# A change to a kernel

A Trainium2 kernel in Tile. Each change is traced through the code before it is run; then its result is given, and at the end why.

## The inputs

From the reference program:

~~~python
D_MODEL = 1024
BATCH = 1
SEQ = 1024
DEPTH = 1
HEAD_DIM = 64
HEADS_PER_GROUP = 8
DILATED_GROUPS = ((128, 1), (512, 4), (2048, 16))
N_GROUPS = len(DILATED_GROUPS)
N_ATTN_HEADS = N_GROUPS * HEADS_PER_GROUP
ATTN_W = N_ATTN_HEADS * HEAD_DIM
ATTN_OUT_W = HEADS_PER_GROUP * HEAD_DIM
BLOCK = 128
REL_BUCKETS = 32
REL_MAX_DISTANCE = 2048
CONV_CHANNELS = D_MODEL
CONV_WIDTH = 31
FFN_HIDDEN = -(-8 * D_MODEL // (3 * 256)) * 256
IN_W = 3 * ATTN_W + 2 * CONV_CHANNELS + 2 * D_MODEL
RMS_EPS = 1e-6
LN_EPS = 1e-5
NEG_INF = -1e30
kernel_name = "hybrid_dilated_attn_conformer_conv_gated_block"
_drawn_inputs = setup_inputs
def setup_inputs(seed: int = 0) -> dict:
    key = jax.random.key(seed)
    ks = jax.random.split(key, 20)
    f32 = jnp.float32
    def nrm(k, shape, scale):
        return jax.random.normal(k, shape, f32) * scale
    def gain(k, shape):
        return 1.0 + 0.05 * jax.random.normal(k, shape, f32)
    return {
        "x": jax.random.normal(ks[0], (BATCH, SEQ, D_MODEL), f32),
        "rel_bias_table": nrm(ks[1], (REL_BUCKETS, N_ATTN_HEADS), 0.2),
        "g_pre_mix": gain(ks[2], (DEPTH, D_MODEL)),
        "w_in": nrm(ks[3], (DEPTH, D_MODEL, IN_W), D_MODEL ** -0.5),
        "b_glu": nrm(ks[4], (DEPTH, 2 * CONV_CHANNELS), 0.02),
        "w_dw": nrm(ks[5], (DEPTH, CONV_WIDTH, CONV_CHANNELS), CONV_WIDTH ** -0.5),
        "b_dw": nrm(ks[6], (DEPTH, CONV_CHANNELS), 0.02),
        "g_conv_ln": gain(ks[7], (DEPTH, CONV_CHANNELS)),
        "b_conv_ln": nrm(ks[8], (DEPTH, CONV_CHANNELS), 0.02),
        "w_conv_out": nrm(ks[9], (DEPTH, CONV_CHANNELS, D_MODEL), CONV_CHANNELS ** -0.5),
        "b_conv_out": nrm(ks[10], (DEPTH, D_MODEL), 0.02),
        "w_attn_out": nrm(ks[11], (DEPTH, ATTN_OUT_W, D_MODEL), ATTN_OUT_W ** -0.5),
        "w_mix_out": nrm(ks[12], (DEPTH, D_MODEL, D_MODEL), D_MODEL ** -0.5),
        "g_post_mix": gain(ks[13], (DEPTH, D_MODEL)),
        "g_pre_ffn": gain(ks[14], (DEPTH, D_MODEL)),
        "w_ffn_in": nrm(ks[15], (DEPTH, D_MODEL, 2 * FFN_HIDDEN), D_MODEL ** -0.5),
        "w_ffn_out": nrm(ks[16], (DEPTH, FFN_HIDDEN, D_MODEL), FFN_HIDDEN ** -0.5),
        "g_post_ffn": gain(ks[17], (DEPTH, D_MODEL)),
    }
def setup_inputs(seed=0):
    import zlib
    import numpy as np
    out = dict(_drawn_inputs(seed))
    spreads = {}
    factors = {'b_glu': 3.046, 'b_conv_ln': 3.637}
    for name, (base, spread) in spreads.items():
        noise = np.random.default_rng([zlib.crc32(name.encode()), seed]).standard_normal(out[name].shape)
        drawn = base * np.exp(spread * noise) if base else spread * noise
        out[name] = __import__('jax').numpy.asarray(drawn.astype(out[name].dtype))
    for name, factor in factors.items():
        out[name] = (out[name] * factor).astype(out[name].dtype)
    return out
~~~

## The kernel

This version passes the check below. Parts that the changes do not touch are left out, as marked.

~~~python
from contextlib import ExitStack
from collections import deque
import math
import concourse.bass as bass
import concourse.tile as tile
from concourse import mybir
from concourse._compat import with_exitstack
F32 = mybir.dt.float32
F32R = mybir.dt.float32r
F16 = mybir.dt.float16
BF16 = mybir.dt.bfloat16
I32 = mybir.dt.int32
AF = mybir.ActivationFunctionType
OP = mybir.AluOpType
AX = mybir.AxisListType
T = 1024
D = 1024
KT = 8
H = 512
FF = 2816
FT = FF // 128
# ... lines 22 to 26 left out
ROOT = 1 / 32
# ... lines 28 to 31 left out
TINY, W_TOP, H_TOP, A_TOP = 2.0 ** -60, 2.0 ** -13, 256.0, 2.0 ** -13
# ... lines 33 to 36 left out
PLAIN = 2
# ... lines 38 to 45 left out
def f(ap):
    return ap if ap.dtype == F16 else ap.bitcast(F32)
class Build:
    def __init__(self, ctx, tc, aps):
        self.tc, self.nc = tc, tc.nc
        self.__dict__.update(aps)
        self.small = ctx.enter_context(tc.tile_pool(name="small", bufs=1))
# ... lines 53 to 59 left out
        self.jobs, self.sent, self.queued = [], 0, 0
        self.f16, self.pre, self.planned, self.scale, self.peak = set(), set(), set(), {}, {}
        self.wsplit = self.nc.vector
    def slot(self, dt=F32, shape=None):
        self.uid += 1
        return self.pool.tile(shape or [128, 1024], dt, tag="b", bufs=NSLOT, name=f"b{self.uid}")
# ... lines 66 to 68 left out
    def half(self, dt=F32, shape=None):
        self.uid += 1
        return self.pool.tile(shape or [128, 512], dt, tag="c", bufs=NHALF, name=f"c{self.uid}")
# ... lines 72 to 79 left out
    def bank(self, tag="g"):
        self.uid += 1
        return self.psum.tile([128, 512], F32, tag=tag, bufs=self.tags[tag], name=f"p{self.uid}")
    def tiny(self, n, tag, bufs, dt=F32):
        self.uid += 1
        return self.small.tile([128, n], dt, tag=tag, bufs=bufs, name=f"{tag}{self.uid}")
    def power(self, dst, src):
        self.nc.vector.tensor_scalar(dst.bitcast(I32), src.bitcast(I32), 0x7F800000, None, op0=OP.bitwise_and)
    def peaks(self, i):
        nc = self.nc
        m = self.tiny(2, "pk", 4)
# ... lines 91 to 97 stand in the diff
        if n == 2:
            self.nc.scalar.activation(p, m[:, 0:1], AF.Identity, bias=m[:, 1:2])
        else:
            self.nc.scalar.copy(p, m[:, 0:1])
        return p
    def bound(self, a, p):
        nc = self.nc
        ps = self.bank(self.stag)
        nc.tensor.matmul(ps[:, 0:1], self.ones16, p, start=True, stop=True)
# ... lines 107 to 112 stand in the diff
        a, w, u = t[:, 0:1], t[:, 1:2], t[:, 2:5]
        self.bound(a, self.peak.pop(i))
        nc.vector.reciprocal(w, a)
        nc.vector.tensor_scalar(u, self.unscale[i >= self.fi0], a, None, op0=OP.mult)
# ... lines 117 to 122 stand in the diff
    def input_scales(self):
        nc = self.nc
# ... lines 125 to 139 stand in the diff
            g = self.small.tile([128, 8], F32, name=f"hg{e}")
            nc.vector.tensor_scalar(g, self.col8(c), t[:, 1:2], None, op0=OP.mult)
            self.gain.append(g)
            self.unscale.append(t[:, 2:5])
            self.top.append(t[:, 1:2])
    def early_scales(self, groups):
        nc = self.nc
        m = self.small.tile([128, 24], F32, name="em")
        t = self.small.tile([128, 5], F32, name="cs")
        self.conv_bias = self.small.tile([128, 8], F32, name="cb")
        for c, x, k in ((0, C_GLN, 32), (1, C_BLN, 1)):
            nc.scalar.activation(self.junk[:, :8], self.col8(x), AF.Square, scale=k * A_TOP, accum_out=m[:, c:c + 1])
        pa = self.total(m[:, 0:2], 2)
        yield 6
        self.bound(t[:, 0:1], pa)
        nc.vector.reciprocal(t[:, 1:2], t[:, 0:1])
        yield 2
        todo = [(e, j) for e, jobs in enumerate(groups) for j in jobs]
        x, ends = None, {len(jobs) + 2 + sum(len(y) for y in groups[:e]): e for e, jobs in enumerate(groups)}
        for n in range(2, len(todo) + 3):
            if x is not None:
                nc.scalar.activation(self.junk, x, AF.Square, scale=W_TOP, accum_out=m[:, n - 1:n])
            x = None
            if n < len(todo) + 2:
                x = self.slot()
                nc.sync.dma_start(x, self.jobs[todo[n - 2][1]][0])
            yield 3
            if n in ends:
                jobs = groups[ends[n]]
                r = self.tiny(1, "er", 2)
                nc.vector.tensor_reduce(r, m[:, n - len(jobs):n], AX.X, OP.add)
                yield 1
                p = self.total(r, 1)
                yield 6
                u = self.small.tile([128, 5], F32, name=f"es{ends[n]}")
                self.bound(u[:, 0:1], p)
                nc.vector.reciprocal(u[:, 1:2], u[:, 0:1])
                nc.vector.tensor_scalar(u[:, 2:5], self.unscale[0], u[:, 0:1], None, op0=OP.mult)
                for j in jobs:
# ... lines 179 to 183 left out
        nc.vector.tensor_scalar(self.conv_bias, self.col8(C_BCO), t[:, 1:2], w, op0=OP.mult, op1=OP.mult)
        nc.vector.tensor_scalar(self.vun, self.scale[groups[0][0]][1], 1 / (KEEP * P_TOP), None, op0=OP.mult)
        self.act_scale, self.conv_un = t[:, 1:2], t[:, 4:5]
    stag = "s"
    def col8(self, c):
        return self.par[:, c:c + 8]
    def bg(self, g):
        e = [g, 0]
        self.gens.append(e)
        return e
    ticks, conv_sums = 0, False
    def later(self, n, step):
        self.plan.setdefault(self.ticks + n, []).append(step)
    def tick(self):
        self.ticks += 1
        for step in self.plan.pop(self.ticks, ()):
# ... lines 200 to 202 left out
        for e in list(self.gens):
            if e[1] > 0:
                e[1] -= 1
                continue
# ... lines 207 to 211 left out
    def beat(self):
        if self.fine is None:
            return
        self.credit += self.RATE
        while self.credit >= 1 and self.fine is not None:
            self.credit -= 1
            if next(self.fine, self) is self:
                self.fine = None
    T, sums = None, None
    def first_sums(self, e):
        while self.T is None:
# ... lines 223 to 235 left out
    def load_ahead(self, i):
        while self.sent < min(len(self.jobs), i + 1):
            j = self.sent
            src, n, kind = self.jobs[j]
            self.raw[j] = self.ring() if kind == "row1" else self.slot()
            self.nc.sync.dma_start(self.raw[j][:, :n], src)
            self.sent += 1
    def part(self, i, c):
        nc = self.nc
        n = self.jobs[i][1]
# ... lines 246 to 250 left out
        if i in self.f16:
            self.scaled_parts(hi[:, s], lo[:, s], r[:, s], self.scale[i][0])
# ... lines 253 to 260 left out
    def scaled_parts(self, hi, lo, x, w):
        self.nc.scalar.activation(hi, x, AF.Copy, scale=w)
        self.nc.vector.scalar_tensor_tensor(lo, x, w, hi, op0=OP.mult, op1=OP.subtract)
# ... lines 264 to 272 left out
    def quarters(self, i, c):
# ... lines 274 to 279 left out
        half = i in self.f16
        sw = None if not half or i in self.pre else self.scale[i][0]
# ... lines 282 to 327 left out
    def weights(self, i):
# ... lines 329 to 340 left out
        return self.hl.pop(i)
    def ready(self, jobs, load, peaks, scales, parts):
        i = jobs[-1]
        if load is not None:
            self.later(load, lambda: self.load_ahead(i))
        if i not in self.f16:
            self.later(parts[0], lambda: self.queue_split(i))
            return
        self.planned.update(jobs)
        if i not in self.early:
            self.later(peaks, lambda: self.peaks(i))
            self.later(scales, lambda: self.scales(i))
        if self.jobs[i][2] == "row2":
            todo = [lambda c=c: self.prescale(i, c) for c in range(2 if i in self.pre else 0)]
            todo += [lambda c=c: self.quarters(i, c) for c in range(3)]
        else:
            todo = [lambda j=j, c=c: self.part(j, c) for j in jobs for c in range(2)]
        for k, x in zip(parts, todo, strict=True):
            self.later(k, x)
    def timed(self, now, then, after):
# ... lines 361 to 364 left out
        if after:
            self.later(14, lambda: self.load_ahead(after[-1]))
        return [self.hl.pop(i) for i in now]
    def pair(self, i):
        J = self.jobs
# ... lines 370 to 374 left out
        if n < len(J) and J[n][2] == "row1":
# ... lines 376 to 380 left out
            todo += [(k, lambda c=c: self.quarters(n + 1, c)) for c, k in enumerate(PC)]
            if self.conv_sums:
                todo.append((22, self.channel_sum))
            self.queued = n + 2
        elif n < len(J):
            self.ready((n, n + 1), 2, 9, 18, (20, 22, 24, 26))
            self.later(16, lambda: self.load_ahead(n + 3))
        for k, s in todo:
            self.plan.setdefault(t + k, []).append(s)
        return self.hl[i]
    def unit(self, w, rhs, nk):
        nc = self.nc
        ps = self.bank()
        hi, lo = w
        for kt in range(nk):
# ... lines 396 to 408 left out
        for kt in range(4):
# ... lines 410 to 415 left out
    def winograd(self, W, T, f11, f12, f21, f22):
        nc = self.nc
        X, Z = self.bank(), self.bank()
        x1, x2, v1 = self.half(), self.half(), self.half()
        self.prod(X, W["A11"], T["B11"], True, False)
        nc.scalar.copy(x1, X)
        self.prod(Z, W["A12"], T["B21"], True, True)
        rest = f11(Z, x1)
        Z = x1 = None
        self.prod(X, W["S2"], T["T2"], False, False)
        nc.scalar.copy(x2, X)
        V = self.bank()
# ... lines 428 to 435 left out
        self.prod(X, W["S3"], T["T3"], False, False)
        rest = f22(X, v1)
        v1 = None
        self.prod(V, W["S4"], T["B22"], False, True)
        if rest:
            rest()
        rest = f12(V, x2)
        V = x2 = None
        self.prod(X, W["A22"], T["T4"], False, True)
# ... lines 445 to 456 stand in the diff
            t1 = self.half()
            nc.vector.tensor_tensor(t1, b11, b12, op=OP.subtract)
            nc.vector.scalar_tensor_tensor(b11, t1, -1.0, b22, op0=OP.mult, op1=OP.subtract)
            keep("T1", t1)
            yield 1
            keep("T2", b11)
            yield 3
# ... lines 464 to 469 stand in the diff
            keep("T3", b22)
            yield 1
            keep("T4", b21)
            yield 0
    def rstd(self, acc, n, eps_col, gap=3):
        nc = self.nc
        nt = n // 128
        ps = self.bank("s")
# ... lines 478 to 480 left out
        st = self.tiny(8, "st", 2)
        rs = self.tiny(8, "rs", 2)
        nc.scalar.activation(st[:, :nt], ps[:, :nt], AF.Sqrt, bias=eps_col)
        nc.vector.reciprocal(rs[:, :nt], st[:, :nt])
# ... lines 485 to 490 left out
        for b in range(0, nt, 4):
            pb = self.bank("s")
            for t in range(b, min(nt, b + 4)):
                nc.tensor.transpose(pb[:, (t - b) * 128:(t - b + 1) * 128],
                                    rs[:, t:t + 1].to_broadcast([128, 128]), self.ident)
            out.append(pb)
        return out
    def consts(self):
        nc = self.nc
        self.ident = self.small.tile([128, 128], F32, name="ident")
        nc.gpsimd.dma_start(self.ident, self.p_ident)
        tab = self.small.tile([33, 24], F32, name="tab")
# ... lines 503 to 505 left out
        self.mean_col = self.small.tile([128, 1], F32, name="mean_col")
        nc.vector.memset(self.mean_col, 1.0 / D)
        self.junk = self.small.tile([128, 1024], BF16, name="junk")
        self.ones16 = self.small.tile([128, 128], BF16, name="ones16")
        nc.vector.memset(self.ones16, 1.0)
        self.eps_rms = self.small.tile([128, 1], F32, name="eps_rms")
        nc.vector.memset(self.eps_rms, RMS_EPS)
        self.eps_ln = self.small.tile([128, 1], F32, name="eps_ln")
        nc.vector.memset(self.eps_ln, LN_EPS)
        warm = self.tiny(1, "warm", 1)
        nc.scalar.activation(warm, self.eps_ln, AF.Square)
    def col(self, c):
        return self.par[:, c:c + 1]
    def bias_lines(self):
# ... lines 520 to 527 left out
        for g in range(3):
            oh, nxt = nxt, load(g + 1) if g < 2 else None
            ps = self.bank()
# ... lines 531 to 540 left out
            self.rep.append(rep)
            yield 14
    def bias_tile(self, g, hp):
        nc = self.nc
        bt = self.tiny(512, "bt", 2)
# ... lines 546 to 551 left out
    def start(self, jobs):
        nc = self.nc
        n = len(jobs)
        xs = [self.slot() for _ in range(KT)]
        for i in jobs:
            self.raw[i] = self.slot()
        self.sent = self.queued = jobs[-1] + 1
        self.gains = self.small.tile([128, 8], F32, name="gains")
        nc.scalar.dma_start(self.gains, self.p_par[:, C_PRE:C_PRE + 8])
        w = [(self.raw[i], self.jobs[i][0]) for i in jobs]
# ... lines 562 to 571 left out
        for kt in range(2, KT):
            nc.sync.dma_start(xs[kt], self.xT[kt])
        self.par = self.small.tile([128, NPAR], F32, name="par")
        nc.gpsimd.dma_start(self.par, self.p_par)
        banks = [[self.bank() for _ in range(2)] for _ in range(n)]
        W = [(self.slot(F32R), self.slot(F32R)) for _ in range(n)]
        self.hH, self.hL, acc = [], [], None
        def weight_parts(i, kt):
            s = slice(kt * 128, (kt + 2) * 128)
            wh, wl = W[i]
            nc.scalar.copy(wh[:, s], self.raw[jobs[i]][:, s])
            nc.vector.tensor_tensor(wl[:, s], self.raw[jobs[i]][:, s], f(wh[:, s]), op=OP.subtract)
# ... lines 584 to 590 left out
        for kt in range(KT):
# ... lines 592 to 613 left out
        for kt in range(KT):
# ... lines 615 to 632 left out
        for hf in range(2):
# ... lines 634 to 640 left out
        for kt in range(KT + 1):
# ... lines 642 to 656 left out
    def gate_out(self, j, sg, hf, ps, raw, un=1.0):
# ... lines 658 to 662 left out
        nc.scalar.activation(s, ps, AF.Sigmoid, bias=self.col(C_BG + j), scale=un)
    def glu_out(self, j, sg, hf, ps, raw, un=None):
# ... lines 665 to 680 left out
        for hf in range(2):
# ... lines 682 to 686 left out
        for hf in range(2):
# ... lines 688 to 705 left out
    def conv(self):
# ... lines 707 to 718 left out
        nxt, src = fetch(0), None
        yield 0
        for b in range(8):
# ... lines 722 to 726 left out
            src = src or phases(nxt)
# ... lines 728 to 748 left out
            src = ahead
# ... lines 750 to 777 left out
    def glu_pair(self, j, job):
# ... lines 779 to 781 left out
        sw, un, neg, _ = self.scale[job]
# ... lines 783 to 915 left out
    def values(self, g, hp):
        x = self.slot(F16, [128, 2 * T])
        d = x.rearrange("p (u e) -> p u e", u=8)
        src = self.d_v[g, hp]
# ... lines 920 to 963 left out
    def attention(self):
        live, s, total = {}, 0, 96
# ... lines 966 to 1014 left out
    def att_s(self, a, p, V, u):
        nc = self.nc
        g, hp, ops, bt, st = p
        if g == 0:
            blocks = [u - 1, u] if u else [u]
        elif g == 1:
            blocks = [u - 1, u] if u % 2 else [u]
        else:
            blocks = [u]
        n = 128 * len(blocks)
        q, k = slice(u * 128, (u + 1) * 128), slice(blocks[0] * 128, blocks[0] * 128 + n)
        ps = self.bank("s")
# ... lines 1027 to 1046 left out
    def tokens_out(self, g, dst, src):
# ... lines 1048 to 1050 left out
        else:
            d = dst.rearrange("(b p c) e -> b p c e", b=2, c=4)
            for b in range(2):
                self.nc.gpsimd.dma_start(d[b], src[:, b::2, :])
    def att_t(self, a):
        nc = self.nc
        nb = len(a["blocks"])
        ps = self.bank("t")
        for hh in range(2):
            for kb in range(nb):
                i = hh * nb + kb
                nc.tensor.transpose(ps[:, i * 128:(i + 1) * 128],
                                    a["sp"][:, hh * 256 + kb * 128:hh * 256 + (kb + 1) * 128], self.ident)
# ... lines 1064 to 1069 left out
    def att_l(self, a):
        hi, lo = a["pt"]
        ps = a.pop("ps")
        n = 2 * len(a["blocks"]) * 128
        self.nc.vector.scalar_tensor_tensor(lo[:, :n], ps[:, :n], P_TOP, hi[:, :n], op0=OP.mult, op1=OP.subtract)
    def att_p(self, a):
        nc = self.nc
        g, hp, u, nb = a["g"], a["hp"], a["u"], len(a["blocks"])
        if u % 4 == 0:
            self.ob = self.bank("o")
        ps = self.ob
        hi, lo = a["pt"]
        for hh in range(2):
            y = ps[:, u % 4 * 128 + hh * 64:u % 4 * 128 + hh * 64 + 64]
            for i, kb in enumerate(a["blocks"]):
# ... lines 1085 to 1096 left out
        if u == 7:
            if g < 2:
                self.tokens_out(g, self.d_att[g, hp], self.O.rearrange("p (u e) -> p u e", u=8))
            else:
                self.merges.append(self.bg(self.merge(hp, a["p"][4], self.O)))
            self.O = None
    def merge(self, hp, st, last):
# ... lines 1104 to 1110 left out
        t = self.tiny(96, "mrg", 2)
# ... lines 1112 to 1114 left out
        nc.vector.tensor_reduce(m, low.rearrange("p g u e -> p u e g"), AX.X, OP.min)
        nc.vector.tensor_tensor(w, low, m.unsqueeze(1).to_broadcast([128, 3, 8, 2]), op=OP.subtract)
# ... lines 1117 to 1119 left out
        nc.vector.tensor_reduce(m, tot.rearrange("p g u e -> p u e g"), AX.X, OP.add)
        nc.vector.reciprocal(r, m)
        x = t[:, 16:32]
        nc.vector.tensor_scalar(x, x, self.vun, None, op0=OP.mult)
        nc.vector.tensor_tensor(w, w, r.unsqueeze(1).to_broadcast([128, 3, 8, 2]), op=OP.mult)
        for g in range(3):
            y = O[g].rearrange("p (u h c) -> p u h c", u=8, h=2)
            a = w[:, g].unsqueeze(3).to_broadcast([128, 8, 2, 64])
# ... lines 1128 to 1139 left out
        for h in range(2):
            ps = self.bank("t")
            for i in range(4):
                u = h * 4 + i
                nc.tensor.transpose(ps[:, i * 128:(i + 1) * 128], O[0][:, u * 128:(u + 1) * 128], self.ident)
# ... lines 1145 to 1147 left out
            if hp > 1:
                nc.vector.tensor_tensor(lo.rearrange("p (m u) -> p u m", u=8)[:, h * 4:h * 4 + 4], y, f(a),
                                        op=OP.subtract)
# ... lines 1151 to 1161 left out
            self.OT[hp] = self.both(x)
            x = None
    spare = None
    def packed(self):
        if self.spare is None:
            x = self.slot(F16, [128, 2 * T])
            self.spare = x[:, T:]
# ... lines 1169 to 1179 stand in the diff
    def conv_norm(self):
        nc = self.nc
        ones = self.ones
        mean = self.slot()
        A = []
        def load():
            A.append(self.slot())
# ... lines 1187 to 1190 left out
        for hf in range(2):
            s = slice(hf * H, (hf + 1) * H)
            ps = self.bank("s")
# ... lines 1194 to 1198 left out
        for b in range(10):
            if b < 4:
                load()
            if b < 8:
                nc.vector.tensor_tensor(A[b], A[b], mean, op=OP.subtract)
            if 0 < b < 9:
                q.append(self.slot())
                nc.scalar.activation(q[-1], A[b - 1], AF.Square)
            if b > 2:
                p = q.pop(0)
# ... lines 1209 to 1213 left out
        pb = yield from self.rstd(q[0], T, self.eps_ln, 8)
        rs = self.slot()
        for hf in range(2):
# ... lines 1217 to 1219 left out
        for b in range(9):
            if b < 8:
                nc.vector.tensor_tensor(A[b], A[b], rs, op=OP.mult)
            if b:
# ... lines 1224 to 1227 left out
                act.append(o)
# ... lines 1229 to 1233 left out
        for b in range(8):
            o = act.pop(0)
            hi, lo = self.two(T)
            for hf in range(2):
                s = slice(hf * H, (hf + 1) * H)
                self.scaled_parts(hi[:, s], lo[:, s], o[:, s], self.act_scale)
                yield 3
            self.cop.append((hi, lo))
            o = None
    def rstd_rows(self, m, e):
        nc = self.nc
        v = self.tiny(4, "rr", 4)
# ... lines 1246 to 1248 left out
        nc.vector.reciprocal(r, t)
# ... lines 1250 to 1253 left out
    def residual(self, banks, x, gain, out, gap=0):
        nc = self.nc
        ss = self.tiny(4, "ss", 4)
        for nh in range(2):
            nc.scalar.activation(out[:, nh * H:(nh + 1) * H], banks[nh], AF.Square, scale=ROOT, accum_out=ss[:, nh:nh + 1])
# ... lines 1259 to 1262 left out
        for nh in range(2):
            s = slice(nh * H, (nh + 1) * H)
            nc.vector.scalar_tensor_tensor(out[:, s], banks[nh], r, gain[:, s], op0=OP.mult, op1=OP.mult)
# ... lines 1266 to 1270 left out
    def mix_norm(self, tt, banks, x):
        nc = self.nc
        x2 = self.ring()
        yield from self.residual(banks, x, self.g_mix, x2)
# ... lines 1275 to 1277 left out
        ss = self.tiny(4, "ss", 4)
        nc.scalar.activation(hn, x2, AF.Square, scale=ROOT, accum_out=ss[:, 0:1])
        r = self.rstd_rows(ss[:, 0:1], self.eps_rms)
        nc.scalar.activation(hn, x2, AF.Copy, scale=r)
        self.hn[tt // 4].append(hn)
        if tt % 4 == 3:
            yield 8
            op, y = [], None
            for kt in range(8):
                ps = self.bank("s")
                for i in range(4):
                    nc.tensor.transpose(ps[:, i * 128:(i + 1) * 128], self.hn[tt // 4][i][:, kt * 128:(kt + 1) * 128], self.ident)
                if y is not None:
                    op.append(self.split(y, H, F16))
# ... lines 1292 to 1304 left out
def build(ctx, tc, aps):
    B = Build(ctx, tc, aps)
# ... lines 1307 to 1309 left out
    def job(src, n=1024, kind=""):
# ... lines 1311 to 1331 left out
    B.fi0 = fi[0][0]
    B.f16 = {*range(glu_jobs[3][0], ao[0]), *range(B.fi0, len(J))}
    B.early = [i for p in vj.values() for i in p] + co
    B.pre = {*range(glu_pairs[0] - 1, min(vj[0, 0]))}
    B.d_conv = [B.dram.tile([128, 1024], F32, name=f"dconv{b}") for b in range(8)]
    B.d_ga = [B.dram.tile([128, 1024], F32, name=f"dga{b}") for b in range(8)]
    B.d_u = [B.dram.tile([128, 1024], F32, name=f"du{b}") for b in range(8)]
    B.d_qk = {(g, hp): [B.dram.tile([256, 1024], F16, name=f"d{n}{g}{hp}") for n in "kq"]
              for g in range(3) for hp in range(4)}
    B.d_gc = [B.dram.tile([128, 1024], F32, name=f"dgc{b}") for b in range(8)]
    B.d_x2 = [B.dram.tile([128, 1024], F32, name=f"dx2{t}") for t in range(8)]
    B.d_q = {n: [B.dram.tile([128, H], F32, name=f"dq{n}_{p}") for p in range(FT // 2)]
             for n in ("A11", "A12", "A22", "S1", "S2", "S3", "S4")}
    B.d_att = {(g, hp): B.dram.tile([T, 128], F32, name=f"datt{g}{hp}") for g in range(2) for hp in range(4)}
    B.d_v = {(g, hp): B.dram.tile([T, 256], F16, name=f"dv{g}{hp}") for g in range(3) for hp in range(4)}
    B.d_ot = [B.dram.tile([128, 1024], F32, name=f"dot{p}") for p in range(2)]
    B.d_st = {(g, hp): B.dram.tile([T, 4], F32, name=f"dst{g}{hp}") for g in range(2) for hp in range(4)}
    def u_out(j, x):
        nc.sync.dma_start(B.d_u[j], x)
        B.un = j + 1
    B.vn, B.un = 0, 0
    j0 = (glu_jobs[0][0], glu_jobs[0][1], glu_jobs[1][0])
    B.banks(g=6, s=2)
    banks = B.start(j0)
    sgs = [B.slot(), B.slot()]
    for hf in range(2):
        B.gate_out(0, sgs[0], hf, banks[0][hf], True)
    for hf in range(2):
        B.glu_out(0, sgs[0], hf, banks[1][hf], True)
    u_out(0, sgs[0])
    for hf in range(2):
        B.gate_out(1, sgs[1], hf, banks[2][hf], True)
    banks = None
    B.stag = "g"
    B.banks(g=5, cv=3)
# ... lines 1367 to 1372 left out
    B.hH, B.hL = B.new
    xs = [[x[:, hf * H:(hf + 1) * H] for x in B.xs] for hf in range(2)]
    B.new = B.xs = B.rs = None
    h = [[(x[:, hf * H:(hf + 1) * H], y[:, hf * H:(hf + 1) * H]) for x, y in zip(B.hH, B.hL)] for hf in range(2)]
    qs = B.bg(B.quarter_sums(xs, (h[0][:4], h[0][4:], h[1][4:]), F16))
# ... lines 1378 to 1389 left out
        for hf in range(2):
# ... lines 1391 to 1404 left out
        B.wsplit = nc.gpsimd
        B.conv_sums = True
        B.bg(conv)
    B.summed = beside
    B.PIECE = 4
# ... lines 1410 to 1415 left out
    B.CONV = (1, 1, 1, 0, 1)
# ... lines 1417 to 1420 left out
    B.T = None
    B.wsplit = nc.vector
    B.PIECE = 4
    for _ in conv:
        pass
    B.gens = [e for e in B.gens if e[0] is not conv]
    B.conv_sums = False
    while B.to_sum:
        B.channel_sum()
    assert bl not in B.gens and es not in B.gens
    B.banks(g=2, s=2, t=2, o=2)
    B.bank("s")
    B.stag = "s"
    B.OT, B.merges = {}, []
# ... lines 1435 to 1437 left out
    for i, (g, hg) in enumerate(vj):
# ... lines 1439 to 1442 left out
        elif i == 4:
            assert cn not in B.gens
            B.later(20, lambda: B.load_ahead(co[0]))
    B.RATE = RU
    B.PIECE = 3
    for n in range(LATE):
        plain_gate(8 - LATE - EARLY + n, late[n], False)
    B.hH = B.hL = None
# ... lines 1451 to 1456 left out
    ws = {}
    for n, hf in [(0, 0), (1, 0), (0, 1), (1, 1)] + [(n, hf) for n in range(2, 8) for hf in range(2)]:
        if hf == 0:
            ws[n] = B.weights(co[n])
            mg[n] = nxt
            nxt = gate_load(B.d_gc[n + 1]) if n < 7 else (gate_load(B.d_ga[0]), gate_load(B.d_gc[0]))
        if B.tags["g"] == 2 and B.fine is None and not any(e in B.gens for e in B.merges):
            B.banks(g=6, s=2)
        if n == 4 and hf == 0:
            op = B.bg(B.out_parts())
        s = slice(hf * H, (hf + 1) * H)
        ps = B.unit(ws[n], lambda kt: tuple(x[:, s] for x in B.cop[kt]), KT)
# ... lines 1469 to 1472 left out
        if hf:
            B.later(9, lambda n=n: nc.sync.dma_start(B.d_gc[n], mg.pop(n)))
            c = None
            del ws[n]
    B.finish(op)
    B.cop = None
    assert B.fine is None
# ... lines 1480 to 1482 left out
        B.banks(g=6, s=2)
    mop = [[None] * 8, [None] * 8]
    rest = lambda: None
    B.PIECE = 1
    B.wsplit = nc.gpsimd
    for n in range(8):
        B.ahead = int(n >= 5)
        w = B.weights(ao[n])
        (c, y), nxt = nxt, (gate_load(B.d_ga[n + 1]), gate_load(B.d_gc[n + 1])) if n < 7 else None
        for hf in range(2):
# ... lines 1493 to 1500 left out
            rest = lambda x=x, c=c[:, s]: nc.vector.tensor_tensor(x[:, H:], c, f(x[:, :H]), op=OP.subtract)
    y = None
    rest()
    B.OT = None
    W = [B.weights(mx[0])]
    B.g_mix = B.row_gain(aps["g_mix_row"])
    B.stag = "s"
    B.hn, B.h2, B.h2f = [[], []], [None, None], [[], []]
    norms = []
    def load_x(tt):
        x = (B.half(), B.half())
        for nh in range(2):
            nc.sync.dma_start(x[nh], aps["x"][tt * 128:(tt + 1) * 128, nh * H:(nh + 1) * H])
        return x
    B.PIECE = 2
    xt = {0: load_x(0), 1: load_x(1)}
    singles = [i for p in fi[:PLAIN] for i in p]
    B.later(1, lambda: B.load_ahead(mx[-1]))
    for e, i in enumerate(singles):
        B.ready((i,), 6 + e, 17 + 2 * e, 35 + 6 * e, (84 + 6 * e, 87 + 6 * e))
    for tiles in ((0, 1), (2,), (3,), (4,), (5,), (6,), (7,)):
        banks = {tt: (B.bank(), B.bank()) for tt in tiles}
        for kt in range(KT):
            if len(W) == kt:
                B.ahead = int(kt < KT - 2)
                W.append(B.weights(mx[kt]))
            for tt in tiles:
                m = mop[tt // 4]
                o = (tt % 4) * 128
                for st, wt, a, b in ((m[kt][:, o:o + 128], W[kt][0], 1, 0), (m[kt][:, o:o + 128], W[kt][1], 0, 0),
                                     (m[kt][:, H + o:H + o + 128], W[kt][0], 0, 1)):
                    for nh in range(2):
                        nc.tensor.matmul(banks[tt][nh], st, wt[:, nh * H:(nh + 1) * H], start=bool(kt == 0 and a),
                                         stop=bool(kt == KT - 1 and b))
# ... lines 1535 to 1538 left out
        B.PIECE = 3
        m = None
        for tt in tiles:
            if tt % 4 == 3:
                mop[tt // 4] = None
            if tt < 6:
                xt[tt + 2] = load_x(tt + 2)
            for e in norms[:-1]:
                B.finish(e)
            norms.append(B.bg(B.mix_norm(tt, banks[tt], xt.pop(tt))))
    for e in norms[:-1]:
# ... lines 1550 to 1555 stand in the diff
        sub = nc.vector.tensor_tensor
        if a12 is None and a22 is None:
            s3 = B.half()
            sub(s3, a11, a21, op=OP.subtract)
            spill(p, "A11", a11)
            spill(p, "S3", s3)
        elif a12 is None:
# ... lines 1563 to 1565 left out
            sub(a11, a21, a11, op=OP.subtract)
            spill(p, "S2", a11)
        else:
            spill(p, "A12", a12)
            s4 = B.half()
            sub(s4, a12, a11, op=OP.subtract)
            spill(p, "S4", s4)
    def ffn_half(j, hf, W):
        o = B.half()
        ps = B.unit(W[0], B.rhs(B.h2[hf]), KT)
        nc.scalar.activation(o, ps, AF.Silu, scale=B.scale[fi[j][0]][1])
        ps = B.unit(W[1], B.rhs(B.h2[hf]), KT)
        nc.vector.scalar_tensor_tensor(o, ps, B.scale[fi[j][1]][1], o, op0=OP.mult, op1=OP.mult)
        held[j, hf] = o
    B.wsplit = nc.vector
    Ws, i = [], fi[PLAIN][1]
    B.ready((i - 1, i), 1, 12, 22, (24, 26, 30))
    B.later(46, lambda: B.load_ahead(i + 2))
    B.later(58, lambda: B.peaks(i + 2))
    for j in range(PLAIN):
        Ws.append((B.weights(fi[j][0]), B.weights(fi[j][1])))
        ffn_half(j, 0, Ws[j])
# ... lines 1588 to 1594 stand in the diff
        Ws[j] = None
    B.summed = lambda: None
# ... lines 1597 to 1603 stand in the diff
                sums(p, q[0], None, q[1], q[3])
                q[1] = q[3] = None
# ... lines 1606 to 1613 stand in the diff
    Wo, al, ws, T2, T3 = {}, {}, {}, {}, {}
    L, R = slice(0, H), slice(H, T)
    def w_load(p, r, c):
        if (p, r) not in Wo:
            Wo[p, r] = B.slot()
        s = (L, R)[c]
        nc.sync.dma_start(Wo[p, r][:, s], wo[2 * p + r][:, s])
    def a_load(k):
        if k < 7 * NP:
            x = B.half()
            nc.sync.dma_start(x, B.d_q[ORDER[k // NP][0]][k % NP])
            al[k] = x
    extra = [(p, 0, 1) for p in range(NP)] + [(p, 1, 1) for p in range(NP)]
    def loads(k):
# ... lines 1628 to 1630 left out
        while extra and (22 - len(extra)) * 30 <= 22 * (k - LEAD + 1):
            w_load(*extra.pop(0))
# ... lines 1633 to 1636 left out
    def splits(k):
        if k >= 7 * NP:
            return
        sub = nc.vector.tensor_tensor
        i, p = divmod(k, NP)
        name = ORDER[i][1]
        x = {"B11": (0, L), "T1": (0, L), "B21": (1, L), "B22": (1, R)}.get(name)
# ... lines 1644 to 1651 stand in the diff
        elif name == "T1":
            sub(t2(p), Wo[p, 1][:, L], t2(p), op=OP.subtract)
        elif name == "B22":
            x = Wo.pop((p, 0))
            sub(x[:, R], Wo.pop((p, 1))[:, R], x[:, R], op=OP.subtract)
            T3[p] = x[:, R]
        elif name == "T3":
            del T3[p]
        elif name == "T4" and p % 2:
            T2[p // 2] = None
    LEAD, AHEAD = 5, 3
    def first():
        yield 14
# ... lines 1665 to 1672 stand in the diff
            nc.vector.tensor_tensor(x, z, x, op=OP.add)
            s[0] = x
            return lambda: nc.scalar.activation(x, x, AF.Silu, scale=un)
        def f22(x, v):
            nc.vector.tensor_tensor(v, x, v, op=OP.add)
            s[1] = v
        def f12(z, x):
            nc.vector.tensor_tensor(x, z, x, op=OP.add)
# ... lines 1681 to 1686 stand in the diff
                    held[1] = x
# ... lines 1688 to 1693 stand in the diff
            else:
                held[0] = s[0]
# ... lines 1696 to 1707 stand in the diff
    C = [[B.slot() for _ in range(4)], []]
# ... lines 1709 to 1715 stand in the diff
        x2 = X2[h * 4 + t]
        square(h, t, c, src)
        o = C[h][t]
        nc.vector.tensor_tensor(o[:, s], src, gain[:, s], op=OP.mult)
        yield gap
        r = B.rstd_rows(SS[h][t][:, c:c + 1], SS[h][t][:, 2:3])
        yield gap
        for s in (L, R):
            nc.vector.scalar_tensor_tensor(o[:, s], o[:, s], r, x2[:, s], op0=OP.mult, op1=OP.add)
            nc.sync.dma_start(aps["out"][(h * 4 + t) * 128:(h * 4 + t + 1) * 128, s], o[:, s])
            yield gap
        C[h][t] = X2[h * 4 + t] = None
    X2, bg = {}, []
# ... lines 1729 to 1731 left out
    def snap(dst, banks):
        for t in range(4):
            nc.scalar.copy(dst[t], banks[t])
    def left0():
        for t in range(4):
# ... lines 1737 to 1740 left out
            nc.vector.tensor_scalar(SS[0][t][:, 2:3], SS[0][t][:, 0:1], RMS_EPS, None, op0=OP.add)
            nc.vector.tensor_tensor(o, o, gain[:, L], op=OP.mult)
            yield 2
    def right1():
        for t in range(4):
            c = C[1][t][:, R]
            square(1, t, 1, c)
            nc.vector.tensor_tensor(c, c, gain[:, R], op=OP.mult)
            nc.vector.tensor_scalar(SS[1][t][:, 2:3], SS[1][t][:, 1:2], RMS_EPS, None, op0=OP.add)
            yield 2
    def half0():
        for t in range(4):
# ... lines 1753 to 1755 left out
            yield from out_norm(0, t, (1, c), 1)
    X, Y = [B.bank("x") for _ in range(4)], None
    for i in range(7):
        if i == 1 or i == 3:
            Y = [B.bank("y") for _ in range(4)]
        acc = Y if i in (1, 3, 4) else X
        outer = i == 6
        def mm(t, k, first, last):
            a, w = al[k], ws[k]
# ... lines 1765 to 1769 left out
        for p in range(n):
            k = i * NP + p
            loads(k + LEAD)
            for t in range(4):
                mm(t, k, p == 0 and i in (0, 1, 3), p == NP - 1)
                if t == 0:
                    splits(k + AHEAD)
# ... lines 1777 to 1782 stand in the diff
            snap([c[:, R] for c in C[0]], X)
        elif i == 3:
            C[1] = [B.slot() for _ in range(4)]
            snap([c[:, R] for c in C[1]], Y)
            for t in range(4):
                x2_load(t)
        elif i == 4:
            bg.append(B.bg(half0()))
        elif i == 5:
            for t in range(4):
                x2_load(4 + t)
                c = C[1][t][:, R]
                nc.vector.tensor_tensor(c, X[t], c, op=OP.add)
            bg.append(B.bg(right1()))
    for t in range(4):
# ... lines 1798 to 1802 left out
        bg.append(B.bg(out_norm(1, t, (0, X[t]), 0)))
    al.clear()
    ws.clear()
    while any(e in B.gens for e in bg):
        B.tick()
    B.pctx.close()
    assert not B.gens, B.gens
    assert B.sent == len(J) and not B.pieces and not B.hl
# ... lines 1811 to 1816 left out
def kernel(**inputs):
    import numpy as np
    import concourse.bacc as bacc
    from concourse.bass_utils import run_bass_kernel_spmd
# ... lines 1821 to 1826 left out
    cols = np.concatenate([w_in[:, 0:3072], w_in[:, 4608:8704]], axis=1)
# ... lines 1828 to 1831 left out
    bg = g["b_glu"][0]
    par = np.concatenate([pc(g["g_pre_mix"][0]), pc(bg[:1024]), pc(bg[1024:]), dw, pc(g["b_dw"][0]),
                          pc(g["g_conv_ln"][0]), pc(g["b_conv_ln"][0]), pc(g["b_conv_out"][0]),
                          pc(g["g_post_mix"][0]), pc(g["g_pre_ffn"][0]), pc(g["g_post_ffn"][0])], axis=1)
    assert par.shape == (128, NPAR)
    off = 255 - np.arange(384)
    onehot = np.zeros((3, 33, 384), np.float32)
    for i, dil in enumerate(DILS):
# ... lines 1840 to 1845 left out
    arrays = {
        "xT": A(g["x"][0].T).reshape(8, 128, 1024),
        "w_in": tiles(cols, 8),
# ... lines 1849 to 1856 left out
        "w_fo": A(g["w_ffn_out"][0]).reshape(FT, 128, 1024),
# ... lines 1858 to 1863 left out
    aps = {n: nc.dram_tensor(n, a.shape, mybir.dt.from_np(a.dtype), kind="ExternalInput").ap()
           for n, a in arrays.items()}
    aps["out"] = nc.dram_tensor("out", (1024, 1024), F32, kind="ExternalOutput").ap()
    with tile.TileContext(nc) as tc:
        with_exitstack(build)(tc, aps)
    r = run_bass_kernel_spmd(nc, [arrays], core_ids=[0])
    return r.results[0]["out"][None]
~~~

## The check

Each version is built for the chip and then run in the instruction-level simulator with its race detector on. The run must end, and the outputs must be finite and agree with the reference within bounds. A version can fail by a data race, a semaphore race, a deadlock, NaN or inf, wrong values, a read of memory that it has not written, or a refusal by the build. The simulator fills memory that was never written with NaN and refuses most reads of bytes that still belong to an earlier tile. Tile gives a tile its slot at its first write; tiles of one tag take their slots in the order in which the code first writes them, while other ready work may be reordered; a deadlock over slots is found when the kernel is built. The race detector takes semaphore waits and drains, with what follows from them, as order. Queue order serves between TensorE's matmuls and transposes, except in the row-tile case below; on another engine it does not order a compute instruction's write after an earlier compute instruction's read, whatever the distance. It also counts as data races, when nothing orders them, two engines on one PSUM bank and 32-partition quadrant, reads included; two matmuls from different row tiles of one tiling mode into one bank and quadrant; and two Pool instructions in which different Q7 cores both read or both write the same 16 partitions, the cores being counted from each operand's start partition. A wait on an engine's compute instruction covers its earlier compute instructions. Most reads of SBUF or PSUM bytes last written under another tensor's name are refused, padding included.

## Change 1, to the kernel above

~~~diff
--- before.py
+++ after.py
@@ -91,7 +91,12 @@
         kind = self.jobs[i][2]
         raws = [self.raw[i - 1], self.raw[i]] if kind in ("row2", "second") else [self.raw[i]]
         for c, r in enumerate(raws):
-            nc.scalar.activation(self.junk, r, AF.Square, scale=W_TOP, accum_out=m[:, c:c + 1])
+            q = self.junk
+            if i == len(self.jobs) - 1:
+                q = self.half(BF16, [128, T])
+                self.squares.append(q)
+            nc.scalar.activation(q, r, AF.Square, scale=W_TOP, accum_out=m[:, c:c + 1])
+        q = None
         self.peak[i] = self.total(m, len(raws))
     def total(self, m, n):
         p = self.tiny(1, "pb", 4, BF16)
@@ -107,6 +112,20 @@
         nc.vector.tensor_scalar(a.bitcast(I32), ps[:, 0:1].bitcast(I32), 1, 0x7F800000,
                                 op0=OP.logical_shift_right, op1=OP.bitwise_and)
         nc.vector.tensor_scalar(a, a, 2.0 ** 64, TINY, op0=OP.mult, op1=OP.max)
+    def root(self, a, m):
+        nc = self.nc
+        ps = self.bank(self.stag)
+        nc.tensor.transpose(ps[:, :128], m.to_broadcast([128, 128]), self.ident)
+        nc.vector.tensor_reduce(a, ps[:, :128], AX.X, OP.max)
+        nc.vector.tensor_scalar(a.bitcast(I32), a.bitcast(I32), 1, 0x7F800000,
+                                op0=OP.logical_shift_right, op1=OP.bitwise_and)
+        nc.vector.tensor_scalar(a, a, 2.0 ** 64, TINY, op0=OP.mult, op1=OP.max)
+    def largest(self, k, c):
+        nc = self.nc
+        q, m = self.tiny(8, "pq", 2), self.tiny(1, "pm", 2)
+        nc.scalar.activation(q, self.col8(c), AF.Square, scale=k)
+        nc.vector.tensor_reduce(m, q, AX.X, OP.max)
+        return m
     def scales(self, i):
         nc = self.nc
         t = self.tiny(5, "sc", 8)
@@ -117,6 +136,19 @@
         self.scale[i] = w, t[:, 2:3], t[:, 3:4], t[:, 4:5]
         if self.jobs[i][2] == "second":
             self.scale[i - 1] = self.scale[i]
+    squares = []
+    def last_bound(self, dst):
+        nc = self.nc
+        ps = self.bank(self.stag)
+        for c, q in enumerate(self.squares):
+            for kt in range(KT):
+                nc.tensor.matmul(ps[:, c:c + 1], q[:, kt * 128:(kt + 1) * 128], self.ones16[:, 0:1],
+                                 start=kt == 0, stop=kt == KT - 1)
+        self.squares.clear()
+        v = self.tiny(2, "lb", 1)
+        a = self.unscale[1][:, 0:1]
+        nc.vector.tensor_scalar(v, ps[:, 0:2], a, a, op0=OP.mult, op1=OP.mult)
+        nc.vector.scalar_tensor_tensor(dst, v[:, 0:1], 2.0 ** 80, v[:, 1:2], op0=OP.mult, op1=OP.mult)
     def prescale(self, i, c):
         r = self.raw[i - 1 + c]
         self.nc.scalar.activation(r, r, AF.Copy, scale=self.scale[i][0])
@@ -125,15 +157,13 @@
         self.gain, self.unscale, self.top = [], [], []
         p = []
         for c in (C_PRE, C_PREF):
-            m = self.tiny(2, "pk", 4)
-            nc.scalar.activation(self.junk[:, :8], self.col8(c), AF.Square, scale=1 / H_TOP, accum_out=m[:, 0:1])
-            p.append(self.total(m, 1))
+            p.append(self.largest(1 / H_TOP, c))
         yield 6
         for e, c in enumerate((C_PRE, C_PREF)):
             if e:
                 yield 12
             t = self.small.tile([128, 5], F32, name=f"hs{e}")
-            self.bound(t[:, 0:1], p[e])
+            self.root(t[:, 0:1], p[e])
             nc.vector.reciprocal(t[:, 1:2], t[:, 0:1])
             for k, x in enumerate((1.0, -1.0, 0.125)):
                 nc.vector.tensor_scalar(t[:, 2 + k:3 + k], t[:, 0:1], x, None, op0=OP.mult)
@@ -445,12 +475,12 @@
         if rest:
             rest()
         f21(X)
-    def quarter_sums(self, B, blocks, dt=F32R):
+    def quarter_sums(self, B, blocks, dt=F32R, by=None):
         nc = self.nc
         T = {n: [] for n in ("T1", "T2", "T3", "T4")}
         T["B11"], T["B21"], T["B22"] = blocks
-        def keep(name, x):
-            x = self.split(x, H, dt)
+        def keep(name, x, by=None):
+            x = self.split(x, H, dt, None, by)
             T[name].append((x[:, :H], x[:, H:]))
         for i in range(4):
             b11, b12, b22 = B[0][i], B[1][i], B[1][i + 4]
@@ -464,6 +494,15 @@
         self.T = T
         for i in range(4):
             b11, b12, b21, b22 = B[0][i], B[1][i], B[0][i + 4], B[1][i + 4]
+            if by:
+                by.tensor_tensor(b22, b22, b12, op=OP.subtract)
+                nc.vector.scalar_tensor_tensor(b21, b11, -1.0, b21, op0=OP.mult, op1=OP.subtract)
+                yield 1
+                keep("T4", b21)
+                yield 0
+                keep("T3", b22, by)
+                yield 0
+                continue
             self.wsplit.tensor_tensor(b22, b22, b12, op=OP.subtract)
             nc.vector.scalar_tensor_tensor(b21, b11, -1.0, b21, op0=OP.mult, op1=OP.subtract)
             yield 0
@@ -1169,11 +1208,14 @@
             return x[:, :T]
         x, self.spare = self.spare, None
         return x
-    def split(self, src, n, dt=F32R):
+    def split(self, src, n, dt=F32R, w=None, by=None):
         nc = self.nc
         s = self.packed() if dt == F16 else self.slot(dt)
+        if w is not None:
+            self.scaled_parts(s[:, :n], s[:, 512:512 + n], src, w)
+            return s
         nc.scalar.copy(s[:, :n], src)
-        nc.vector.tensor_tensor(s[:, 512:512 + n], src, f(s[:, :n]), op=OP.subtract)
+        (by or nc.vector).tensor_tensor(s[:, 512:512 + n], src, f(s[:, :n]), op=OP.subtract)
         return s
     def rhs(self, ops):
         return lambda kt: (ops[kt][:, :512], ops[kt][:, 512:])
@@ -1550,6 +1592,32 @@
         B.finish(e)
     B.PIECE = 4
     held = {}
+    sq = B.small.tile([128, 2 * FT - 1], F32, name="sq")
+    sw = B.small.tile([128, FT], F32, name="sw")
+    fs = B.small.tile([128, 8], F32, name="fs")
+    a_top, a_scale, w_top, w_scale, f_un, f_root = (fs[:, i:i + 1] for i in range(6))
+    def measure(n, x):
+        nc.scalar.activation(B.junk[:, :H], x, AF.Square, scale=W_TOP, accum_out=sq[:, n:n + 1])
+    def w_square(n):
+        x = B.slot()
+        nc.sync.dma_start(x, aps["w_fo"][n])
+        B.later(14, lambda: nc.scalar.activation(B.junk, x, AF.Square, scale=W_TOP, accum_out=sw[:, n:n + 1]))
+    def power_of(dst, inv, cols):
+        nc.vector.tensor_reduce(dst, cols, AX.X, OP.max)
+        yield 2
+        B.root(dst, dst)
+        yield 0
+        nc.vector.reciprocal(inv, dst)
+    def activation_power():
+        yield 5
+        yield from power_of(a_top, a_scale, sq)
+        nc.vector.tensor_tensor(f_un, a_top, w_top, op=OP.mult)
+        nc.vector.tensor_scalar(f_root, f_un, ROOT, None, op0=OP.mult)
+    def weight_power():
+        yield 9
+        B.last_bound(sq[:, 0:1])
+        yield 1
+        yield from power_of(w_top, w_scale, sw)
     def spill(p, name, x):
         nc.sync.dma_start(B.d_q[name][p], x)
     def sums(p, a11, a12, a21, a22):
@@ -1588,7 +1656,7 @@
     B.finish(norms[-1])
     B.g_mix = None
     h2 = [[(x[:, :H], x[:, H:]) for x in y] for y in B.h2]
-    qs = B.bg(B.quarter_sums(B.h2f, (h2[0][:4], h2[0][4:], h2[1][4:]), F16))
+    qs = B.bg(B.quarter_sums(B.h2f, (h2[0][:4], h2[0][4:], h2[1][4:]), F16, nc.gpsimd))
     h2 = None
     for j in range(PLAIN):
         ffn_half(j, 1, Ws[j])
@@ -1597,7 +1665,7 @@
     B.first_sums(qs)
     B.h2 = B.h2f = None
     for j in range(0, PLAIN, 2):
-        def plain_sums(n, p=j // 2, q=[held.pop((j + e, hf)) for e in range(2) for hf in range(2)]):
+        def plain_sums(n, p=j // 2, q=[held[j + e, hf] for e in range(2) for hf in range(2)]):
             if n == 0:
                 sums(p, q[0], None, q[1], None)
             elif n == 1:
@@ -1606,8 +1674,12 @@
             else:
                 sums(p, q[0], q[2], None, None)
                 q.clear()
+        for n, x in enumerate([held[j + e, hf] for e in range(2) for hf in range(2)]):
+            B.later((10, 11, 12, 15)[n], lambda n=n, x=x: measure(2 * j + n + 1, x))
+        x = None
         for n in range(3):
             B.later(30 + 5 * n + j, lambda n=n, f=plain_sums: f(n))
+        held.clear()
     NP = FT // 2
     ORDER = (("A11", "B11"), ("A12", "B21"), ("S2", "T2"), ("S1", "T1"), ("S4", "B22"), ("S3", "T3"), ("A22", "T4"))
     wo = aps["w_fo"]
@@ -1644,8 +1716,8 @@
         x = Wo[p, x[0]][:, x[1]] if x else T3[p] if name == "T3" else t2(p)
         if name == "T2":
             sub(x, Wo[p, 1][:, R], Wo[p, 0][:, L], op=OP.subtract)
-        al[k] = B.split(al[k], H)
-        ws[k] = B.split(x, H)
+        al[k] = B.split(al[k], H, F16, a_scale)
+        ws[k] = B.split(x, H, F16, w_scale)
         if name == "B21":
             x = Wo[p, 0]
             sub(x[:, L], x[:, R], x[:, L], op=OP.subtract)
@@ -1665,8 +1737,9 @@
         for k in range(AHEAD):
             splits(k)
             yield 3
+    w_sent, done = 0, None
     for j in range(PLAIN, FT):
-        s = [None, None]
+        s, results = [None, None], []
         un, neg = None, None
         p, odd = divmod(j, 2)
         def f11(z, x):
@@ -1681,6 +1754,7 @@
             def rest():
                 nc.scalar.activation(x, x, AF.Silu, scale=un)
                 nc.vector.scalar_tensor_tensor(x, s[1], neg, x, op0=OP.mult, op1=OP.mult)
+                results.append(x)
                 if odd:
                     sums(p, held[0], None, held[1], x)
                 else:
@@ -1688,6 +1762,7 @@
             return rest
         def f21(x):
             nc.vector.scalar_tensor_tensor(s[0], x, neg, s[0], op0=OP.mult, op1=OP.mult)
+            results.append(s[0])
             if odd:
                 sums(p, held[0], s[0], held[1], None)
                 held.clear()
@@ -1696,12 +1771,25 @@
                 sums(p, held[0], None, held[1], None)
         w = B.pair(fi[j][1])
         un, neg = B.scale[fi[j][1]][1:3]
+        if j > PLAIN:
+            for c, x in enumerate(done):
+                B.later(1 + c, lambda c=c, x=x, n=2 * j - 1: measure(n + c, x))
+            done = x = None
+            for c in range(1 + (j < 8)):
+                if w_sent < FT:
+                    B.later(4 * c, lambda n=w_sent: w_square(n))
+                    w_sent += 1
+        if j == FT - 2:
+            assert w_sent == FT
+            B.bg(weight_power())
         if j == FT - 1:
+            B.bg(activation_power())
             for k in range(LEAD):
                 loads(k)
             B.bg(first())
         B.winograd(w, B.T, f11, f12, f21, f22)
-        w = None
+        w, done = None, results if j < FT - 1 else None
+        results = None
     B.T = None
     gain = B.row_gain(aps["g_ffn_row"])
     B.banks(x=4, y=4)
@@ -1709,7 +1797,7 @@
     SS = [[B.tiny(4, "so", 8) for _ in range(4)] for _ in range(2)]
     def square(h, t, c, src):
         q = B.half()
-        nc.scalar.activation(q, src, AF.Square, scale=ROOT, accum_out=SS[h][t][:, c:c + 1])
+        nc.scalar.activation(q, src, AF.Square, scale=f_root, accum_out=SS[h][t][:, c:c + 1])
     def out_norm(h, t, last, gap):
         c, src = last
         s = (L, R)[c]
@@ -1777,6 +1865,7 @@
             del al[k], ws[k]
         if i == 0:
             snap([c[:, L] for c in C[0]], X)
+            nc.vector.tensor_scalar(gain, gain, f_un, None, op0=OP.mult)
         elif i == 1:
             bg.append(B.bg(left0()))
         elif i == 2:
~~~

### Trace

1. Hunks in order.
- `peaks`: for the last job the square goes to a "c" half tile `[128, T]` BF16, kept in `self.squares`.
- `root`, `largest`: new; tags "pq", "pm", and one bank of `self.stag`.
- `last_bound`: matmuls of the kept squares into `ps[:, 0:2]`, result into `sq[:, 0:1]`.
- `input_scales`: `total`/`bound` replaced by `largest`/`root`.
- `quarter_sums`, `split`: optional Pool engine, optional scale `w`.
- `build`: new tiles `sq` [128, 43], `sw` [128, 22], `fs` [128, 8]; helpers `measure`, `w_square`, `power_of`, and two generators.
- Plain results are measured; a `held.clear()` is added.
- `splits`: F16 parts, scaled by `a_scale` and `w_scale`.
- Pair loop: `results`, `done`, measure steps, `w_square` steps, generators at j = 20 and 21.
- Output: `f_root` in `square`, `gain` times `f_un` after i == 0.

2. `peaks`. A `[128, 1024]` BF16 tile is 2048 bytes per partition, the same as `[128, 512]` F32 in tag "c". With two raws, two half slots are held until `self.squares.clear()`. `q = None` drops the local name. NHALF is in a left-out line, so slot pressure cannot be totalled.

3. `root`. Does it read a legal operand? `m.to_broadcast([128, 128])` is a [128, 1] F32 column, transposed against `self.ident` into `ps[:, :128]`, 512 bytes in one bank. VectorE reduces it along X, so each partition obtains the maximum over all partitions. With M = (g/256)^2 and g near 1.17, the exponent is -16; the shift and mask followed by 2^64 give 2^-8. Elements of h are at most about 32 * 1.17 * 256 = 9600, and sums of four are 38400, below the F16 limit. For `root(dst, dst)`, the transpose reads before the reduce writes, and Tile tracks that dependency.

4. `last_bound`. For each c, eight matmuls contract K, with `start` at kt = 0 and `stop` at kt = 7. The second group begins after the first ends. The Trainium skill's PSUM page states that first_mm clears bits and not data, so column 0 survives the second group's start. The magnitude is 2^-52 * 2^-32 * 2^80 = 2^-4 for unit norms, so `a_top` is 2^-2 and `a_scale` 4. The hard limit 32 * 32 * 1.37 = 1400 becomes about 5600, which is safe. Whether `peaks` of the last job precedes the generator's `yield 9` depends on the left-out lines of `pair`; this stays open.

5. `quarter_sums` on Pool. `by.tensor_tensor(b22, b22, b12)` takes `h2f` sources, and the `split` subtraction takes `src` and `s`. In the printed helper these are SBUF tiles; no PSUM operand reaches Pool. T3 and T4 swap their order of keeping, but each goes to its own list by name.

6. Columns of `sq`. The plain block runs at `2 * j + n + 1` with j = 0 and n = 0..3, so columns 1..4, at ticks 10, 11, 12, 15. The sums start at tick 30, so values are measured before the in-place `sub(a11, a21, a11)`. In the pair loop, j = 3 gives n = 5 and columns 5, 6; j = 12 gives 23, 24; j = 21 gives 41, 42. Column 0 comes from `last_bound`. All 43 columns have a planned writer. The measure steps use `B.later(1 + c, ...)`, with delays 1 and 2.

7. Columns of `sw`. The count: j = 3..7 send two each, 10 in all; j = 8..19 send one each, 12 more. At j = 20 `w_sent` is 22, so `assert w_sent == FT` holds. The assertion counts schedulings, not executions. The question is whether each scheduled step executes.

8. `B.later(4 * c, lambda n=w_sent: w_square(n))` has delay 0 for c = 0. `later` files the step with `self.plan.setdefault(self.ticks + n, [])`. `tick` does `self.ticks += 1` and only then `self.plan.pop(self.ticks, ())`. Take `ticks` = 500 in main code at j = 3: the c = 0 step goes under key 500, and the next tick pops 501. The c = 1 step goes under 504 and is popped. Key 500 was popped before this point, and `ticks` only grows. The call stands in the loop body of `build`, not inside a step, so no printed iteration over that key is under way; such a list would already have been popped anyway.

9. By hand: j = 3 sends n = 0 (lost) and n = 1 (run); j = 4 sends 2 (lost) and 3 (run); j = 7 sends 8 (lost) and 9 (run). From j = 8, `range(1 + (j < 8))` has c = 0 alone, so n = 10..21 are all lost. Written columns of `sw` are 1, 3, 5, 7, 9; seventeen of 22 have no writer. `w_square` is called from nowhere else in the printed diff, and no memset touches `sw`.

10. The reader is `weight_power`, whose `power_of(w_top, w_scale, sw)` executes `nc.vector.tensor_reduce(dst, cols, AX.X, OP.max)` over all 22 columns. Seventeen were never written and hold NaN. Could a later writer fill them? None is planned. If NaN propagates, it continues through `root`, `w_scale`, every `ws[k]` split and `f_un`. The first event is nevertheless the read itself.

11. Remaining places. `activation_power` starts one generator before `first()`; its reciprocal falls near tick 11 and `splits` near tick 16, so `a_scale` and `f_un` are written first. `gain` is scaled after i == 0, and `left0` uses it from i == 1. `f_root` is `f_un * ROOT`, which restores the mean square. These are consistent. `results` is read by closures only during that j's `winograd`, before it is set to None.

12. Weighing. The lost zero-delay steps are certain on every schedule, since they are decided while the Python code runs. Slot pressure and the `peaks` timing are only open possibilities. The forecast is a read of never-written columns of `sw`.

Verdict before the run: it reads memory that it has not written, or goes out of bounds (chance of passing: 6 in 100).

### Result

The version read memory that it had not written, or went out of bounds.

~~~text
RuntimeError: Attempt to read data for sbuf tensor sw_11495 (id: 1145) accessed memory that's partially uninitialized
~~~

## Trying a fix

Steps 8 to 10 found it: `sw_11495` is the [128, 22] tile `sw`, partially uninitialized because the c = 0 `w_square` calls are filed under a spent tick. Every scheduled call needs a future key; shifting both delays by one supplies that without changing `later`.

~~~diff
--- before.py
+++ after.py
@@ -1778,5 +1778,5 @@
             for c in range(1 + (j < 8)):
                 if w_sent < FT:
-                    B.later(4 * c, lambda n=w_sent: w_square(n))
+                    B.later(1 + 4 * c, lambda n=w_sent: w_square(n))
                     w_sent += 1
         if j == FT - 2:
~~~

The loads now fall at delays 1 and 5 and their squares at 15 and 19, so all 22 columns of `sw` should be written before `weight_power` starts at j = 20. Seventeen more full slots are each held for 14 ticks, and NSLOT is in a left-out line, so a slot deadlock is the main new risk. The timing of `peaks` against `last_bound` could also hide a second fault. Both seem less likely than a pass. Chance of passing: 77 in 100.

The patched version read memory that it had not written, or went out of bounds.

~~~text
RuntimeError: Attempt to read data for sbuf tensor sq_11494 (id: 1144) accessed memory that's partially uninitialized
~~~

### A second try, on top of the first

The first fault is gone, and one that it hid now shows: the message names `sq_11494`, the [128, 43] tile, and no longer `sw`. The plain measure lambdas bind `n` and `x` but look up `j` in `build` when they run. They are filed at j = 0 with delays 10, 11, 12 and 15, and no printed line ticks before the pair loop sets `j` to 2. They therefore write columns 5 to 8, which the pair loop writes too, with its own column bound by `n=2 * j - 1`. Columns 1 to 4 keep no writer, against step 6, and `activation_power` reduces all 43. A repair has to fix the column when the step is filed, so it goes into the default argument. The other printed steps filed with `later` in these loops bind their numbers.

~~~diff
--- before.py
+++ after.py
@@ -1676,5 +1676,5 @@
                 q.clear()
         for n, x in enumerate([held[j + e, hf] for e in range(2) for hf in range(2)]):
-            B.later((10, 11, 12, 15)[n], lambda n=n, x=x: measure(2 * j + n + 1, x))
+            B.later((10, 11, 12, 15)[n], lambda n=2 * j + n + 1, x=x: measure(n, x))
         x = None
         for n in range(3):
~~~

With the column bound at j = 0, the four steps write columns 1 to 4, the pair loop writes 5 to 42 and `last_bound` writes column 0, which makes all 43. No tile, tick or slot count changes, and the build already passed with the added loads. What remains is whatever the stopped run hid: a race, an F16 overflow or a loss of precision in the last product. That is less likely than a pass. Chance of passing: 84 in 100.

The patched version passed the check.

The run confirms both repairs together: all columns of `sw` and `sq` are written before they are read, and the added loads cause no slot deadlock; the patched version was not run on a chip. The patch cures both faults and gives up no part of the change. The `sq` hunk was not run without the `sw` hunk. That the stray writes land in columns 5 to 8 assumes that `j` is still 2 at those ticks, which left-out lines decide.

## Why change 1 failed

Two rules decide the case; the code and Python supply them, and the simulator refuses what they leave unwritten. `tick` advances `ticks` before it pops a key, so a step filed from the `build` loop needs a delay of at least 1. A lambda looks up a loop variable when it runs, unless a default argument binds it when it is made, so a deferred `measure` took the `j` of a later loop.

`assert w_sent == FT` guards neither, since it counts `w_square` steps filed and not steps run, and does not count `measure` steps at all. Before the change neither `sq` nor `sw` existed, and the output was squared with the constant `ROOT`, so no result depended on these steps.

The fault is real on a chip too: the maximum over `sw` would take in the leftover bytes of its unwritten columns, and `w_scale` and `f_un` follow from it. The late `j` does the same to `sq`, and through it to `a_scale`. The size of the error was not measured.

The trace in hindsight. The forecast was right, by the right cause. Steps 7 to 10 decided it, and their counts hold: 22 sent, 17 lost, 5 written.

Step 6 is false in "so columns 1..4, at ticks 10, 11, 12, 15" and in "All 43 columns have a planned writer". It read `j` as 0, its value when the steps are filed and not when they run. The run of the first try showed this second fault, which the first had hidden because `sw` is reduced at j = 20 and `sq` at j = 21.

The open doubts of steps 2 and 4 rest on left-out lines. The patched version keeps those lines and passes, so neither is a fault in it. The tick estimates in step 11 also rest on left-out lines.

To carry over. When work is deferred through a tick plan, check that the smallest delay lies after the tick already popped, and that each lambda binds every loop variable that may change before it runs. An assertion on a counter of scheduled steps does not show that they ran.
